# Interleaving the layer-1 attention projections (q halves with z pairs) and re-timing the gate, q and k preparation steps

A Trainium2 kernel in Tile, reviewed for correctness before it was run.

## The reference

~~~python
import jax, jax.numpy as jnp
from jax import lax
import numpy as np
D_MODEL = 2048
BATCH = 1
SEQ = 256
DEPTH = 2
GRID_W = 64
CTX_LEN = 256
N_MIXERS = 3
EXPAND = 2
D_BRANCH = EXPAND * D_MODEL
FNET_GROUPS = 16
FNET_GROUP_DIM = D_BRANCH // FNET_GROUPS
ATTN_HEAD_DIM = 64
ATTN_Q_HEADS = D_BRANCH // ATTN_HEAD_DIM
ATTN_KV_HEADS = 8
ATTN_GROUP = ATTN_Q_HEADS // ATTN_KV_HEADS
WINDOW = 128
ATTN_BLOCK = 128
ROPE_BASE = 10000.0
GMLP_CHUNK = 128
GMLP_GROUPS = 16
GMLP_GROUP_DIM = D_BRANCH // GMLP_GROUPS
EPS = 1e-6
NEG_INF = -1e30
kernel_name = 'hybrid_fnet_swa_gmlp_prefix_dit'
def _rmsnorm(x, g):
    x32 = x.astype(jnp.float32)
    y = x32 * lax.rsqrt(jnp.mean(x32 * x32, axis=-1, keepdims=True) + EPS)
    return (y * g.astype(jnp.float32)).astype(x.dtype)
def _layernorm(x, g, b):
    x32 = x.astype(jnp.float32)
    mu = jnp.mean(x32, axis=-1, keepdims=True)
    var = jnp.mean(jnp.square(x32 - mu), axis=-1, keepdims=True)
    y = (x32 - mu) * lax.rsqrt(var + EPS)
    return (y * g.astype(jnp.float32) + b.astype(jnp.float32)).astype(x.dtype)
def _rope_half(xp, pos):
    nf = xp.shape[-1] // 2
    inv = ROPE_BASE ** (-jnp.arange(nf, dtype=jnp.float32) / nf)
    ang = pos[:, None] * inv[None, :]
    cos = jnp.cos(ang)[None, :, None, :]
    sin = jnp.sin(ang)[None, :, None, :]
    x1, x2 = xp[..., :nf], xp[..., nf:]
    return jnp.concatenate([x1 * cos - x2 * sin, x1 * sin + x2 * cos], axis=-1)
def _axial_rope(x, rows, cols):
    half = x.shape[-1] // 2
    x32 = x.astype(jnp.float32)
    out = jnp.concatenate([_rope_half(x32[..., :half], rows), _rope_half(x32[..., half:], cols)], axis=-1)
    return out.astype(x.dtype)
def _fourier_branch(h, w_in, w_mix):
    b, n, _ = h.shape
    u, z = jnp.split(h @ w_in, 2, axis=-1)
    ug = u.reshape(b, n, FNET_GROUPS, FNET_GROUP_DIM).astype(jnp.float32)
    f = jnp.fft.fft2(ug, axes=(1, 3), norm='ortho').real.astype(h.dtype)
    f = jnp.einsum('bngc,gcd->bngd', f, w_mix).reshape(b, n, D_BRANCH)
    return f * jax.nn.silu(z)
def _gmlp_branch(h, w_in, w_s, b_s, ln_g, ln_b):
    b, n, _ = h.shape
    uv, z = jnp.split(h @ w_in, [2 * D_BRANCH], axis=-1)
    u, v = jnp.split(jax.nn.gelu(uv), 2, axis=-1)
    v = _layernorm(v, ln_g, ln_b)
    vc = v.reshape(b, n // GMLP_CHUNK, GMLP_CHUNK, GMLP_GROUPS, GMLP_GROUP_DIM)
    s = jnp.einsum('gst,bktgc->bksgc', w_s, vc) + b_s.T[:, :, None]
    return u * s.reshape(b, n, D_BRANCH) * jax.nn.silu(z)
def _attend_with_sink(q, k, v, sink, mask=None):
    s = jnp.einsum('bqhgd,bkhd->bhgqk', q, k).astype(jnp.float32) * (ATTN_HEAD_DIM ** -0.5)
    if mask is not None:
        s = jnp.where(mask, s, NEG_INF)
    sk = jnp.broadcast_to(sink.astype(jnp.float32)[None, :, :, None, None], s.shape[:-1] + (1,))
    p = jax.nn.softmax(jnp.concatenate([s, sk], axis=-1), axis=-1)[..., :-1]
    return jnp.einsum('bhgqk,bkhd->bqhgd', p.astype(v.dtype), v)
def _attention_branch(h, hc, w_in, sink, rows, cols, need_ctx):
    b, n, _ = h.shape
    lc = hc.shape[1]
    kvw = ATTN_KV_HEADS * ATTN_HEAD_DIM
    q, k, v, z = jnp.split(h @ w_in, [D_BRANCH, D_BRANCH + kvw, D_BRANCH + 2 * kvw], axis=-1)
    kc, vc = jnp.split(hc @ w_in[:, D_BRANCH:D_BRANCH + 2 * kvw], 2, axis=-1)
    kc = kc.reshape(b, lc, ATTN_KV_HEADS, ATTN_HEAD_DIM)
    vc = vc.reshape(b, lc, ATTN_KV_HEADS, ATTN_HEAD_DIM)
    sink = sink.reshape(ATTN_KV_HEADS, ATTN_GROUP)
    q = _axial_rope(q.reshape(b, n, ATTN_Q_HEADS, ATTN_HEAD_DIM), rows, cols)
    k = _axial_rope(k.reshape(b, n, ATTN_KV_HEADS, ATTN_HEAD_DIM), rows, cols)
    v = v.reshape(b, n, ATTN_KV_HEADS, ATTN_HEAD_DIM)
    nb = n // ATTN_BLOCK
    qb = q.reshape(b, nb, ATTN_BLOCK, ATTN_KV_HEADS, ATTN_GROUP, ATTN_HEAD_DIM)
    def band(t):
        tp = jnp.pad(t, ((0, 0), (ATTN_BLOCK, ATTN_BLOCK), (0, 0), (0, 0)))
        tp = tp.reshape(b, nb + 2, ATTN_BLOCK, ATTN_KV_HEADS, ATTN_HEAD_DIM)
        return jnp.concatenate([tp[:, :-2], tp[:, 1:-1], tp[:, 2:]], axis=2)
    kw, vw = band(k), band(v)
    q_off = jnp.arange(ATTN_BLOCK)
    k_off = jnp.arange(3 * ATTN_BLOCK) - ATTN_BLOCK
    ctx_mask = jnp.ones((ATTN_BLOCK, lc), dtype=bool)
    def block(args):
        qi, ki, vi, blk = args
        qpos = blk * ATTN_BLOCK + q_off
        kpos = blk * ATTN_BLOCK + k_off
        valid = (jnp.abs(qpos[:, None] - kpos[None, :]) <= WINDOW) & ((kpos >= 0) & (kpos < n))[None, :]
        mask = jnp.concatenate([valid, ctx_mask], axis=1)
        keys = jnp.concatenate([ki, kc], axis=1)
        vals = jnp.concatenate([vi, vc], axis=1)
        return _attend_with_sink(qi, keys, vals, sink, mask)
    o = lax.map(block, (jnp.moveaxis(qb, 1, 0), jnp.moveaxis(kw, 1, 0), jnp.moveaxis(vw, 1, 0), jnp.arange(nb)))
    y = jnp.moveaxis(o, 0, 1).reshape(b, n, D_BRANCH) * jax.nn.silu(z)
    if not need_ctx:
        return y, None
    qc = (hc @ w_in[:, :D_BRANCH]).reshape(b, lc, ATTN_KV_HEADS, ATTN_GROUP, ATTN_HEAD_DIM)
    zc = hc @ w_in[:, D_BRANCH + 2 * kvw:]
    oc = _attend_with_sink(qc, kc, vc, sink).reshape(b, lc, D_BRANCH)
    return y, oc * jax.nn.silu(zc)
def setup_inputs(seed: int = 0) -> dict:
    key = jax.random.key(seed)
    ks = jax.random.split(key, 18)
    n_of = [len(range(m, DEPTH, N_MIXERS)) for m in range(N_MIXERS)]
    kvw2 = 2 * ATTN_KV_HEADS * ATTN_HEAD_DIM
    def nrm(k, shape, s):
        return jax.random.normal(k, shape, jnp.float32) * s
    return {
        'x': nrm(ks[0], (BATCH, SEQ, D_MODEL), 1.0),
        'c': nrm(ks[1], (BATCH, D_MODEL), 1.0),
        'ctx': nrm(ks[2], (BATCH, CTX_LEN, D_MODEL), 1.0),
        'c_ctx': nrm(ks[3], (D_MODEL,), 1.0),
        'norm_g': 1.0 + nrm(ks[4], (DEPTH, D_MODEL), 0.02),
        'ada_w': nrm(ks[5], (DEPTH, D_MODEL, 3 * D_MODEL), 0.5 * D_MODEL ** -0.5),
        'ada_b': nrm(ks[6], (DEPTH, 3 * D_MODEL), 0.02),
        'w_out': nrm(ks[7], (DEPTH, D_BRANCH, D_MODEL), D_BRANCH ** -0.5),
        'fnet_w_in': nrm(ks[8], (n_of[0], D_MODEL, 2 * D_BRANCH), D_MODEL ** -0.5),
        'fnet_w_mix': nrm(ks[9], (n_of[0], FNET_GROUPS, FNET_GROUP_DIM, FNET_GROUP_DIM), FNET_GROUP_DIM ** -0.5),
        'attn_w_in': nrm(ks[10], (n_of[1], D_MODEL, 2 * D_BRANCH + kvw2), D_MODEL ** -0.5),
        'attn_sink': nrm(ks[11], (n_of[1], ATTN_Q_HEADS), 0.5),
        'gmlp_w_in': nrm(ks[12], (n_of[2], D_MODEL, 3 * D_BRANCH), D_MODEL ** -0.5),
        'gmlp_w_s': nrm(ks[13], (n_of[2], GMLP_GROUPS, GMLP_CHUNK, GMLP_CHUNK), GMLP_CHUNK ** -0.5),
        'gmlp_b_s': 1.0 + nrm(ks[14], (n_of[2], GMLP_GROUPS, GMLP_CHUNK), 0.02),
        'gmlp_ln_g': 1.0 + nrm(ks[15], (n_of[2], D_BRANCH), 0.02),
        'gmlp_ln_b': nrm(ks[16], (n_of[2], D_BRANCH), 0.02),
        'final_g': 1.0 + nrm(ks[17], (D_MODEL,), 0.02),
    }
def reference(x, c, ctx, c_ctx, norm_g, ada_w, ada_b, w_out, fnet_w_in, fnet_w_mix, attn_w_in, attn_sink,
              gmlp_w_in, gmlp_w_s, gmlp_b_s, gmlp_ln_g, gmlp_ln_b, final_g):
    n = x.shape[1]
    ROWS = n // GRID_W
    rows = jnp.repeat(jnp.arange(ROWS, dtype=jnp.float32), GRID_W)
    cols = jnp.tile(jnp.arange(GRID_W, dtype=jnp.float32), ROWS)
    xc = ctx
    for i in range(DEPTH):
        kind, j = i % N_MIXERS, i // N_MIXERS
        need_ctx = i < DEPTH - 1
        shift, scale, gate = jnp.split((jax.nn.silu(c) @ ada_w[i] + ada_b[i])[:, None, :], 3, axis=-1)
        h = _rmsnorm(x, norm_g[i]) * (1 + scale) + shift
        hc = None
        if need_ctx or kind == 1:
            shift_c, scale_c, gate_c = jnp.split(jax.nn.silu(c_ctx) @ ada_w[i] + ada_b[i], 3)
            hc = _rmsnorm(xc, norm_g[i]) * (1 + scale_c) + shift_c
        if kind == 0:
            y = _fourier_branch(h, fnet_w_in[j], fnet_w_mix[j])
            yc = _fourier_branch(hc, fnet_w_in[j], fnet_w_mix[j]) if need_ctx else None
        elif kind == 1:
            y, yc = _attention_branch(h, hc, attn_w_in[j], attn_sink[j], rows, cols, need_ctx)
        else:
            y = _gmlp_branch(h, gmlp_w_in[j], gmlp_w_s[j], gmlp_b_s[j], gmlp_ln_g[j], gmlp_ln_b[j])
            yc = (_gmlp_branch(hc, gmlp_w_in[j], gmlp_w_s[j], gmlp_b_s[j], gmlp_ln_g[j], gmlp_ln_b[j])
                  if need_ctx else None)
        x = x + gate * (y @ w_out[i])
        if need_ctx:
            xc = xc + gate_c * (yc @ w_out[i])
    return _rmsnorm(x, final_g)
_drawn_inputs = setup_inputs
def setup_inputs(seed=0):
    import zlib
    import numpy as np
    out = dict(_drawn_inputs(seed))
    spreads = {}
    factors = {'ctx': 4.084, 'norm_g': 8.0, 'ada_b': 4.499, 'attn_sink': 8.0, 'final_g': 2.823}
    for name, (base, spread) in spreads.items():
        noise = np.random.default_rng([zlib.crc32(name.encode()), seed]).standard_normal(out[name].shape)
        drawn = base * np.exp(spread * noise) if base else spread * noise
        out[name] = __import__('jax').numpy.asarray(drawn.astype(out[name].dtype))
    for name, factor in factors.items():
        out[name] = (out[name] * factor).astype(out[name].dtype)
    return out
~~~

## The kernel before

This version passed the check below.

Parts that the change does not touch are left out, as marked.

~~~python
from contextlib import ExitStack, contextmanager, nullcontext
import numpy as np
import concourse.bass as bass
import concourse.tile as tile
from concourse import mybir
from concourse._compat import with_exitstack
from concourse.masks import make_identity
F32 = mybir.dt.float32
F32R = mybir.dt.float32r
F16 = mybir.dt.float16
AF = mybir.ActivationFunctionType
ALU = mybir.AluOpType
AX = mybir.AxisListType
P = 128
D = 2048
KT = D // P
DB = 4096
NB = DB // P
N = 256
G = 16
GD = 256
EPS = 1e-6
PS = 32768.0
# ... lines 24 to 26 left out
def tile_dit(ctx: ExitStack, tc: tile.TileContext, a: dict, out: bass.AP):
    nc = tc.nc
    V, S, PE, GP = nc.vector, nc.scalar, nc.tensor, nc.gpsimd
    const = ctx.enter_context(tc.tile_pool(name="const", bufs=1))
    rawp = ctx.enter_context(tc.tile_pool(name="raw", bufs=3))
    wsp = ctx.enter_context(tc.tile_pool(name="ws", bufs=6))
    actp = ctx.enter_context(tc.tile_pool(name="act", bufs=33))
    pp = ctx.enter_context(tc.tile_pool(name="ps", bufs=8, space=bass.MemoryType.PSUM))
    dram = ctx.enter_context(tc.tile_pool(name="dram", bufs=1, space=bass.MemoryType.DRAM))
    sp_engine = mybir.EngineType.SP
    def psum():
        return pp.tile([P, 512], F32, tag="ps", name="ps")
    def raw(src, q=None):
        t = rawp.tile([P, D], F32, tag="raw", name="raw")
# ... lines 41 to 44 left out
    def act(dt=F32):
        return actp.tile([P, 512], dt, tag="act", name="act")
    def cload(name, shape, q=None, pool=const):
        t = pool.tile(shape, F32, tag=name, name=name)
# ... lines 49 to 54 left out
    def half_split(t, i):
        h = wsp.tile([P, 1024], F32R, tag="ws", name="wh")
        l = wsp.tile([P, 1024], F32R, tag="ws", name="wl")
        split(h, l, t[:, i * 1024 : (i + 1) * 1024])
        return h, l
    def tiny(dt=F32, n=1, tag="tn"):
        return adap.tile([P, n], dt, tag=tag, name="tn", bufs=12 if tag == "tn" else 3)
    def squares(t, c):
        for i in range(2):
            junk = actp.tile([P, 1024], BF16, tag="act", name="sq")
# ... lines 65 to 108 left out
    def split16(t, i, up):
        w = wsp.tile([P, 2, 1024], F16, tag="ws", name="wf")
# ... lines 111 to 120 left out
    def rsqrt(pool, src, w, tag, ahead=None, high=None):
        v = pool.tile([P, w], F32, tag=tag + "v", name=tag + "v")
        t = pool.tile([P, w], F32, tag=tag + "s", name=tag + "s")
        r = pool.tile([P, w], F32, tag=tag + "r", name=tag + "r")
# ... lines 125 to 136 left out
    ident = const.tile([P, P], F32, name="ident")
    make_identity(nc, ident)
    ones = const.tile([P, 1], F32, name="ones")
    GP.memset(ones, 1.0)
    mhalf, pow_end = const.tile([P, 4], F32, name="mhalf"), [None]
# ... lines 142 to 147 left out
    gs0 = const.tile([P, KT, 2], F32, name="gs0")
    sh0 = const.tile([P, KT, 2], F32, name="sh0")
    gt0 = const.tile([P, KT, 2], F32, name="gt0")
    gs1 = const.tile([P, KT, 2], F32, name="gs1")
    sh1 = const.tile([P, KT, 2], F32, name="sh1")
    gt1 = const.tile([P, KT, 1], F32, name="gt1")
# ... lines 154 to 160 left out
    def fold_uh(v, g, kh):
        m = wsp.tile([P, 8, 127], F32, tag="ws", name="wm")
        fold_end[0] = V.tensor_tensor(m, v[:, :, 0, :], v[:, :, 1, :], op=ALU.subtract).ins
        if g < 2:
            t = wsp.tile([P, 8, 127], F32, tag="ws", name="wp")
            V.tensor_tensor(t, v[:, :, 0, :], v[:, :, 1, :], op=ALU.add)
            return t, m
        if kh == 0 and g > 2:
            V.tensor_tensor(v[:, :, 0, :], v[:, :, 0, :], v[:, :, 1, :], op=ALU.add)
        else:
# ... lines 171 to 173 left out
    def split_part(nm, t):
        l = wfp.tile([P, 8, 127], F32R, tag="wf", name=f"w{nm}l")
        h = wfp.tile([P, 8, 127], F32R, tag="wf", name=f"w{nm}h")
# ... lines 177 to 181 left out
    adap = lay0.enter_context(tc.tile_pool(name="ada", bufs=1))
    r_bc = adap.tile([P, 512], F32, name="r_bc")
    c32 = adap.tile([P, KT, 32], F32, name="c32")
    onesb = adap.tile([P, P], BF16, name="onesb")
    GP.memset(onesb, 1.0)
    nrm = adap.tile([P, 42], F32, name="nrm")
# ... lines 188 to 193 left out
    sx = sta.enter_context(tc.tile_pool(name="sx", reuse_waits="tile", bufs=1))
    with tc.tile_pool(name="st", reuse_waits="tile", bufs=1, side="right") as st:
        xn = [sx.tile([P, D], F32, name=f"xn{t}") for t in range(4)]
        for t in range(4):
            nc.sync.dma_start(xn[t], a["x2"][t * P : (t + 1) * P, :])
        ss = st.tile([P, 4], F32, name="ss")
        rr = st.tile([P, 4], F32, name="rr")
        f0 = st.tile([P, KT, 2], F32, name="f0")
        sh16 = st.tile([P, KT, 2], F32, name="sh16")
        dump = st.tile([P, D], F32, tag="raw2", name="dump", bufs=2)
        sxd = std.enter_context(tc.tile_pool(name="sxd", reuse_waits="tile", bufs=1, side="right"))
        dm = sxd.tile([P, 2, N], F32, name="dm")
        nc.scalar.dma_start(dm, a["dmat"])
        dh = sxd.tile([P, 4, N], F32R, name="dh")
        dl = sxd.tile([P, 4, N], F32R, name="dl")
# ... lines 209 to 215 left out
        def raw_st(src, until, slots=7, kind=None):
            slot = min([r for r in ring[:slots] if kind in (None, r[0])], key=lambda r: r[1])
            slot[1] = until
            if slot[0] == "raw":
                return raw(src)
            t = (st if slot[0] == "raw2" else sxd).tile([P, D], F32, tag=slot[0], name=slot[0], bufs=2)
# ... lines 222 to 240 left out
        def ada_rows():
            rows = st.tile([P, 512], F32, tag="rows", name="rows")
# ... lines 243 to 266 left out
        def x_split(nb, ss_=(0, 1)):
            for s in ss_:
                hl = [wsp.tile([P, 1024], F32R, tag="ws", name=n_) for n_ in ("xh", "xl")]
# ... lines 270 to 308 left out
        def u_step(g, nm, k):
            c0, c1 = dict(m=(128, 256), p=(0, 130))[nm]
            if k == 0:
                if nm == "m" and g < 2:
                    if not both:
                        both.append(psum())
# ... lines 315 to 319 left out
            h, l = hx[k]
            return mm3(ou[g][nm], wh[:, k % 8, :], wl[:, k % 8, :], h[:, :, c0:c1], l[:, :, c0:c1], k == 0 and (g, nm) != (1, "m"), k == KT - 1 and (g, nm) != (0, "m"))
        def sp_step(k):
            if k == 0:
# ... lines 324 to 343 left out
        def opening_step(p):
# ... lines 345 to 376 left out
            if us_:
                for k in us_:
                    dft_unit(k, (1,))
                    evac_dft(k)
            elif p > 6 and fl[1]:
                fill_pe(fl[1])
            for k in range(8):
                if k // 4 * 4 + 2 == p:
                    scale_hx(k)
            if p % 4 == 0 and p:
                fix_f0(p // 4 - 1)
        uload = {4: (0, 0), 6: (1, 0), 7: (0, 1)}
# ... lines 389 to 392 left out
        wfp = us.enter_context(tc.tile_pool(name="wfp", reuse_waits="tile", bufs=8))
# ... lines 394 to 404 left out
        ua = us.enter_context(tc.tile_pool(name="ua", reuse_waits="tile", bufs=2))
        m_end = [None] * 3
        def load_m(g):
            m = ua.tile([P, 2, GD], F32, tag="m", name="m", bufs=1)
            nc.scalar.dma_start(m, a["wm"][g])
            mt = wsp.tile([P, 2, GD], F32, tag="ws", name="mt")
            lr = ua.tile([P, 2, GD], F32R, tag="ml", name="ml")
            mh = ua.tile([P, 2, GD], F32R, tag="mh", name="mh")
# ... lines 413 to 424 left out
            pqh = ua.tile([P, 512], F32R, tag="pqh", name="pqh")
            pql = ua.tile([P, 512], F32R, tag="pql", name="pql")
            split(pqh, pql, o)
            sp = ua.tile([96, GD], F32R, tag="sp", name="sp")
# ... lines 429 to 431 left out
        cst = ua.tile([P, 4, P], F32, name="cst", bufs=1)
        nc.scalar.dma_start(cst, a["cst"])
        ch = ua.tile([P, 4, P], F32R, name="ch", bufs=1)
        cl = ua.tile([P, 4, P], F32R, name="cl", bufs=1)
        mk = cload("mk", [96, G], nc.scalar, adap)
        wsr = wsp.tile([P, 512], F32, tag="ws", name="wsr")
# ... lines 438 to 450 left out
        spw = wsp.tile([P, 1024], F32R, tag="ws", name="spw")
# ... lines 452 to 484 left out
        def split_ws(nm, t):
            l = wsp.tile([P, 8, 127], F32R, tag="ws", name=f"w{nm}l")
            h = wsp.tile([P, 8, 127], F32R, tag="ws", name=f"w{nm}h")
            split(h, l, t)
            return h, l
        def fold_2(kh, nm):
# ... lines 491 to 494 left out
            m = wsp.tile([P, 8, 127], F32, tag="ws", name="wm")
# ... lines 496 to 538 left out
    fd = [dram.tile([P, 512], F32, name=f"fd{b}") for b in range(NB)]
    up = us.enter_context(tc.tile_pool(name="up", reuse_waits="tile", bufs=2))
# ... lines 541 to 546 left out
    asp = up.tile([96, 2, 130], F32R, name="asp", bufs=1)
    ea = adap.tile([P, 1], F32, name="ea")
    def h_bound(gs, sh, short=True):
        m = adap.tile([P, 2], F32, name="hm")
# ... lines 551 to 560 left out
    for g in range(G):
        for j in {13: (8, 9), 14: (10, 11)}.get(g, (g - 5,) if 5 <= g < 13 else ()):
            t = up.tile([P, 1024], F32, name="pz", tag="pz", bufs=1)
# ... lines 564 to 598 left out
        if g == 0:
            am = []
            for i in range(2):
                mh = up.tile([P, 2, P], F32R, name=f"mh{i}", bufs=1)
                ml = up.tile([P, 2, P], F32R, name=f"ml{i}", bufs=1)
# ... lines 604 to 649 left out
        ph = up.tile([127, 2, 130], F32R, tag="aph", name="aph")
        pl = up.tile([127, 2, 130], F32R, tag="apl", name="apl")
        split(ph, pl, oa["p"])
        evacs.append((last_cast[0], last_sub[0]))
        def mix(g=g, mh=mh, ml=ml, ph=ph, pl=pl, pqh=pqh, pql=pql, sp=sp):
            for db in range(2):
# ... lines 656 to 664 left out
                gsb = up.tile([P, 2, P], F32, tag="gsb", name="gsb")
                S.copy(gsb, gv)
                ft = up.tile([P, 2, N], F32, tag="ft", name="ft")
# ... lines 668 to 683 left out
    def ada_jobs():
        for pieces in ((0,), (1, 2, 3)):
            for kh in range(2):
                cb = adap.tile([P, 2, 1024], F32, tag="cb", name="cb")
                with tc.issue_after(hs_end[2]):
                    nc.gpsimd.dma_start(cb, a["crow"][:, kh].broadcast_to([P, 2, 1024]))
                with tc.issue_after(hs_end[1]):
                    S.activation(cb, cb, AF.Silu)
                order = [(i, fg) for i in pieces for fg in range(8)]
                if kh == 1 and len(pieces) == 3:
                    thirds = [(3, fg) for fg in range(8)]
                    order = order[:4] + [o for pair in zip(order[4:12], thirds) for o in pair] + order[12:16]
                if True:
                    for i, fg in order:
                        for f in range(2):
                            q = slice(f * 1024, f * 1024 + 1024)
                            if f == 0:
                                wf = adat.tile([P, 1024], F32, tag="zr", name="zr", bufs=2)
                                nc.sync.dma_start(wf, a["adw"][i, kh, fg][:, q])
                            else:
                                wf = wsp.tile([P, 1024], F32, tag="ws", name="wa")
                                nc.gpsimd.dma_start(wf, a["adw"][i, kh, fg][:, q])
                            for s in range(2 if i < 3 else 1):
                                V.tensor_tensor_reduce(junk if s == 0 and i < 3 else wf, wf, cb[:, s], 1.0, 0.0, ALU.mult, ALU.add, acc[:, i, kh, fg * 2 + f, s : s + 1])
                        if kh == 1 and fg == 7:
                            ada_done(i)
                        yield
# ... lines 711 to 714 left out
    adat = lay0.enter_context(tc.tile_pool(name="adat", bufs=1))
    junk = adat.tile([P, 1024], F32, name="junk")
    acc = adat.tile([P, 4, 2, KT, 2], F32, name="acc")
    scn = adat.tile([P, 108], F32, name="scn")
# ... lines 719 to 763 left out
    with tc.tile_pool(name="yp", reuse_waits="tile", bufs=32) as ypool:
        ys = []
        for b in range(NB):
            y = ypool.tile([P, 512], F32, tag="y", name="y")
# ... lines 768 to 770 left out
        def make_hs(k):
            xt = act()
            hs_end[2] = nc.gpsimd.dma_start(xt, a["xT"][:, k, :]).ins
            hl = actp.tile([P, 1024], F16, tag="act", name="act")
# ... lines 775 to 784 left out
        def y_split0(i):
            for j in range(2):
                k = i % 16 * 2 + j
                if k < 28:
                    if i < 16:
                        t = (ypool if k > 1 else actp).tile([P, 1024], F16, tag="y" if k > 1 else "act", name="y")
# ... lines 791 to 799 left out
        if True:
# ... lines 801 to 841 left out
            for b in range(4, NB):
# ... lines 843 to 852 left out
                for k in range(KT):
                    if k == 1 and b + 1 < NB:
                        with tc.issue_after(r):
                            sc[b + 1] = weight_scale(sb[b + 1], ea)
# ... lines 857 to 896 left out
        hbd = dram.tile([P, 2], F32, name="hbd")
# ... lines 898 to 921 left out
        for i in range(32):
# ... lines 923 to 957 left out
            for j, b in [(j, b) for b in range(8) for j in range(2)] if edge else [(j, b) for j in range(2) for b in range(8)]:
                q = slice(b * P, (b + 1) * P)
                last = i == 31 and (j, b) == (1, 7)
                if last:
                    sums.append(psum())
# ... lines 963 to 965 left out
                with tc.issue_after(st_end[0]) if last else nullcontext():
                    e = mm3(o[b], w[j][0][:, q], w[j][1][:, q], *yy[i, j], kg + j == 0, kg * 2 + j == NB - 1)
                if kg == 15 and j == 1:
                    evac0(sw * 8 + b, o[b])
    V.tensor_reduce(yq[:, 16:17], scn[:, 4:22], axis=AX.X, op=ALU.add)
    fine = yq[:, 31:32].bitcast(I32)
    x1d = dram.tile([2, P, D], F32, name="x1d")
    gated = dram.tile([1, D], F32, name="gated")
    kd = dram.tile([2, 4, P, 512], F32, name="kd")
# ... lines 975 to 984 left out
    ssum = [const.tile([P, 4], F32, name=f"ssum{i}") for i in range(2)]
    for d, b in zip(ssum, sums):
        V.tensor_reduce(d, b.rearrange("p (i t c) -> p t i c", i=2, t=4)[:, :, :, 0], axis=AX.X, op=ALU.add)
    r4h = const.tile([P, 4], F32R, name="r4h")
    r4l = const.tile([P, 4], F32R, name="r4l")
# ... lines 990 to 992 left out
    with tc.issue_after(st_end[0]):
        o = psum()
        PE.transpose(o[0:KT, 0:P], gt1.rearrange("p k s -> p (k s)"), ident)
        gr = const.tile([KT, P], F32, name="gr")
# ... lines 997 to 1002 left out
    for t in range(4):
        for i, rp in enumerate((r4h, r4l)):
            bc_end = PE.matmul(r_ps[t // 2][:, t % 2 * P : (t % 2 + 1) * P], rp[:, t : t + 1].broadcast_to([P, P]), identr, start=i == 0 and t % 2 == 0, stop=i == 1 and t % 2 == 1).ins
    with tc.issue_after(bc_end):
        x1_turn(1, 2)
    lay0.close()
    l1c = ctx.enter_context(tc.tile_pool(name="l1c", reuse_waits="tile", bufs=1))
# ... lines 1010 to 1012 left out
    nsink = l1c.tile([P, 64], F32, name="nsink")
    V.tensor_scalar(nsink, sink, -1.0, None, op0=ALU.mult)
    V.tensor_scalar(sink, sink, -float(np.log(PS)), None, op0=ALU.add)
    def roped(dst, src, tb, pool, tag="rt", eng=V, tab=rope):
        t2 = pool.tile([P, 512], F32, tag=tag, name="rt")
# ... lines 1018 to 1025 left out
    with tc.tile_pool(name="h1", reuse_waits="tile", bufs=12) as h1p:
        hz, zx = [], []
        v01, vs = [], []
        dsc = h1p.tile([P, 8], F32, name="dsc", bufs=1)
        ksc = h1p.tile([P, 7], F32, name="ksc", bufs=1)
        kx, ku, hdn = (ksc[:, c : c + 1] for c in (4, 5, 6))
        sqs1 = h1p.tile([P, 8, 2], F32, name="sqs1", bufs=1)
        ident16 = h1p.tile([P, P], F16, name="ident16", bufs=1)
        S.copy(ident16, ident)
        kT = []
        with tc.tile_pool(name="kvp", reuse_waits="tile", bufs=2) as kvp:
            ends = []
            oner = kvp.tile([P, P], F32R, name="oner", bufs=1)
            S.activation(oner, ident, AF.Identity, bias=1.0, scale=0.0)
            for k in range(KT):
                if k % 2 == 0:
                    zx.append(h1p.tile([P, 1024], F16, tag="h1", name="hzx"))
                z2 = zx[k // 2][:, k % 2 * 512 : k % 2 * 512 + 512], kvp.tile([P, 512], F16, tag="hz", name="hz", bufs=16)
                t = kvp.tile([P, 512], F32, tag="ht", name="ht")
# ... lines 1045 to 1061 left out
            scn = kvp.tile([P, 27], F32, name="scn", bufs=1)
# ... lines 1063 to 1069 left out
            def loads2(n):
                for j in [next(scans1) for _ in range(n)]:
                    t = kvp.tile([P, 1024], F32, tag="pz", name="pz", bufs=4)
# ... lines 1073 to 1131 left out
            dn = [actp.tile([P, 4, 2, 64], F32, tag="act", name="dn") for _ in range(2)]
            for i in range(2):
                V.tensor_scalar(dn[i].bitcast(I32), ex[:, i * N : (i + 1) * N].rearrange("p (h d) -> p h d", d=64).unsqueeze(2).broadcast_to([P, 4, 2, 64]), 23, None, op0=ALU.logical_shift_left)
            for tb in range(4):
                t = vs[tb][0]
                va = actp.tile([P, 8, P], F16, tag="act", name="v")
# ... lines 1138 to 1142 left out
        def layer1_f32(sl):
            xt = [sl.tile([P, D], F32, name=f"xt{tb}") for tb in range(2)]
            hT = sl.tile([P, KT, N], F32, name="hT")
            yT = sl.tile([P, NB, N], F32, name="yT")
            kv = [sl.tile([P, 4, 512], F32, name=f"kv{i}") for i in range(2)]
            tab = sl.tile([P, 2, 2, 64], F32, name="tab")
            s1 = sl.tile([P, 2], F32, name="s1")
            sm = sl.tile([P, 3], F32, name="sm", bufs=2)
# ... lines 1151 to 1154 left out
            for tb in range(2):
                nc.sync.dma_start(xt[tb], x1d[tb])
                n = rawp.tile([P, D], F32, tag="raw", name="raw")
# ... lines 1158 to 1163 left out
            def head(h, r, q, kT, v, oo):
                pT = wsp.tile([P, 4, N], F32, tag="ws", name="pT")
                for tb in range(2):
                    o = psum()
                    PE.matmul(o, q[r, tb * P : (tb + 1) * P], kT[r, :], start=True, stop=True)
                    m = sl.tile([P, 3], F32, tag="sm", name="m", bufs=2)
# ... lines 1170 to 1182 left out
            for hk in range(8):
# ... lines 1184 to 1189 left out
                qT = wsp.tile([P, 4, N], F32, tag="ws", name="qT")
# ... lines 1191 to 1197 left out
                two = actp.tile([P, 4, 2, 64], F32, tag="act", name="two")
# ... lines 1199 to 1219 left out
            for nm, kn, c0, cn in (("wo1a", 4, 0, 1), ("wo1b", 2, 512, 2), ("wo1c", 4, 1536, 1)):
                o = [[psum() for _ in range(cn)] for _ in range(2)]
                for kg in range(NB // kn):
                    w = wsp.tile([P, 1024], F32, tag="ws", name="w"), wsp.tile([P, 1024], F32, tag="ws", name="w")
# ... lines 1224 to 1237 left out
            for tb in range(2):
                n = rawp.tile([P, D], F32, tag="raw", name="raw")
# ... lines 1240 to 1245 left out
        with tc.tile_pool(name="at", reuse_waits="tile", bufs=2) as at:
# ... lines 1247 to 1253 left out
            def y_split(k):
                t = act(F32R) if k < 8 else (h1p if k < 28 else fin[0]).tile([P, 512], F32R, tag="h1" if k < 28 else "ys", name="ys", bufs=12 if k < 28 else 4)
# ... lines 1256 to 1275 left out
            def y_half(j):
                t = fin[0].tile([P, 1024], F16, tag="yf", name="yf", bufs=12)
# ... lines 1278 to 1283 left out
            def w_scaled(t, i):
                h, l = (wsp.tile([P, 1024], F32R, tag="ws", name=n_) for n_ in ("wh", "wl"))
# ... lines 1286 to 1289 left out
            def o1_step(k, os_, wh, wl):
                while len(yh) <= min(k + 4, NB - 1) and (len(yh) < 28 or fin):
                    y_split(len(yh))
                for tb in range(2):
# ... lines 1294 to 1305 left out
                for j in range(4):
                    PE.transpose(o[:, j * P : (j + 1) * P], dn[half][:, j].rearrange("p c d -> p (c d)"), ident)
                V.tensor_scalar(dsc[:, half * 4 : half * 4 + 4], o[:, 0::P], dnk, dnk, op0=ALU.mult, op1=ALU.mult)
            def prep_kk(hk):
                kkh = at.tile([P, 512], F16, tag="kkh", name="kkh")
                kkl = at.tile([P, 512], F16, tag="kkl", name="kkl")
                b = (hk % 2) * 64
                src = kT[hk // 2][b : b + 64, :]
                for c in (0, 64):
                    S.copy(kkh[c : c + 64, :], src)
                for c in (0, 64):
                    (GP if hk else V).tensor_tensor(kkl[c : c + 64, :], src, kkh[b : b + 64, :], op=ALU.subtract)
                kk[hk] = (kkh, kkl)
            def q_squares(hk, oq):
                sq = at.tile([P, 2, 3], F32, tag="sq", name="sq")
                qt = at.tile([P, 8, 2, P], F16, tag="qt", name="qt")
                qq[hk] = qt, sq[:, :, 2]
                qw[hk] = oq, sq, [act(), act()]
                for tb in range(2):
                    S.activation(act(), oq[tb], AF.Square, scale=dnk, accum_out=sqs1[:, hk, tb : tb + 1])
            def q_scale(hk):
                x, up, sc = (qw[hk][1][:, :, c] for c in range(3))
                V.tensor_scalar(x, sqs1[:, hk], 2.0**-70, None, op0=ALU.max)
                V.tensor_scalar(x.bitcast(I32), x.bitcast(I32), 24, 23, op0=ALU.logical_shift_right, op1=ALU.logical_shift_left)
                V.tensor_scalar(up.bitcast(I32), x.bitcast(I32), -1.0, 204.0 * 2**23, op0=ALU.mult, op1=ALU.add)
                V.tensor_scalar(sc.bitcast(I32), x.bitcast(I32), kx.bitcast(I32), -30.0 * 2**23 - 2.0**31, op0=ALU.add, op1=ALU.add)
            def q_rope(hk, tb):
                roped(qw[hk][2][tb], qw[hk][0][tb], tb, actp, "act")
            def q_parts(hk, tb):
                qt, qr, up = qq[hk][0], qw[hk][2][tb], qw[hk][1][:, tb, 1:2]
                f = actp.tile([P, 1024], F16, tag="act", name="fq")
                S.activation(f[:, 0:512], qr, AF.Copy, scale=up)
                V.scalar_tensor_tensor(f[:, 512:1024], qr, up, f[:, 0:512], op0=ALU.mult, op1=ALU.subtract)
                if hk:
                    nc.sync.dma_start_transpose(qt[:, :, tb, :], f)
                else:
                    pe_turn(qt, f, tb)
            def pe_turn(ft, f, tb):
                o = pp.tile([P, 8, P], F16, tag="ps", name="ps")
                for j in range(8):
                    pe_last[0] = PE.transpose(o[:, j, :], f[:, j * P : (j + 1) * P], ident16).ins
                return (S.copy if tb == 0 else V.tensor_copy)(ft[:, :, tb, :], o).ins
            pe_last, chain = [None], {}
            @contextmanager
            def in_order():
                traced = nc.cur_bb.bb.instructions
                n = len(traced)
                yield
                for i in traced[n:]:
                    if i.engine in (last_cast[0].engine, last_sub[0].engine, sp_engine):
                        if i.engine in chain:
                            tc.add_manual_dep(i, chain[i.engine], mybir.DependencyInfo(mybir.DependencyClass.NoSync, mybir.DependencyReason.DATA), reason="issue_after")
                        chain[i.engine] = i.name
            order = [("q", 0)]
            for hk in range(8):
                if hk < 7:
                    order.append(("q", hk + 1))
                order += [("z", b) for b in range(hk * 4, hk * 4 + 4)]
            srcs = [(kind, n, i) for kind, n in order for i in range(4 if kind == "q" else 1)]
            ulist = [(kind, n, i * 2 + j) for kind, n, i in srcs for j in range(2)] + [("o", n, 0) for n in range(14)]
            wq_, rt, wt, oq_, oz_ = {}, {}, {}, {}, {}
            def load(r):
                if r < len(srcs):
                    kind, n, i = srcs[r]
                    rt[r] = raw(a["wq"][n, i] if kind == "q" else a["wz1"][n])
                elif r < len(srcs) + 7:
                    rt[r] = raw(a["wo1a"][r - len(srcs)])
            def wtile(j, w, dt):
                if j % 4 == 3:
                    return at.tile([P, w], dt, tag="wx", name="wx", bufs=2)
                return wsp.tile([P, w], dt, tag="ws", name="wf")
            def cast(r):
                if r < len(srcs):
                    h, l = wtile(r, D, F16), wtile(r, D, F16)
                    last_cast[0] = S.activation(h, rt[r], AF.Copy, scale=upk).ins
                    wt[r] = h, l
            def sub(r):
                if r < len(srcs):
                    h, l = wt[r]
                    last_sub[0] = V.scalar_tensor_tensor(l, rt[r], upk, h, op0=ALU.mult, op1=ALU.subtract).ins
                    load(r + 3)
            def o_split(u):
                n = ulist[u][1]
                h, l = (wtile(n, 1024, F32R) for _ in range(2))
                split(h, l, rt[len(srcs) + n // 2][:, n % 2 * 1024 : n % 2 * 1024 + 1024])
                wt["o", n] = h, l
                if n % 2:
                    load(len(srcs) + n // 2 + 3)
            def emit_unit(p):
                if p >= len(ulist):
                    return
                kind, n, i = ulist[p]
                with tc.issue_after(pe_last[0]) if pe_last[0] else nullcontext():
                    if kind == "o":
                        if n == 0:
                            oA.extend([psum(), psum()])
                        h, l = wt.pop(("o", n))
                        for j in range(2):
                            pe_last[0] = o1_step(n * 2 + j, oA, *(t[:, j * 512 : (j + 1) * 512] for t in (h, l)))
                        return
                    h, l = (t[:, p % 2 * 1024 : p % 2 * 1024 + 1024] for t in wt[p // 2])
                    if kind == "q":
                        if i == 0:
                            oq_[n] = [psum(), psum()]
                        for j in range(2):
                            k = i * 2 + j
                            q = slice(j * 512, (j + 1) * 512)
                            for tb in range(2):
                                t = hz[k][0]
                                pe_last[0] = mm3(oq_[n][tb], t[:, tb * P : (tb + 1) * P], t[:, N + tb * P : N + (tb + 1) * P], h[:, q], l[:, q], k == 0, k == KT - 1)
                    else:
                        if (n % 2, i) == (0, 0):
# ... lines 1418 to 1423 left out
            def gate(m):
                th = at.tile([P, 512], F32, tag="th", name="th", bufs=2)
# ... lines 1426 to 1431 left out
            def stage_s(b):
# ... lines 1433 to 1436 left out
                mx, sm, es = (at.tile([P, 2, 2], F32, tag=n_, name=n_) for n_ in ("mx", "sm", "es"))
                so = {}
                for tb in range(2):
                    for hh in range(2):
                        so[hh, tb] = psum()
                    for n, (jj, kx_) in enumerate(((j, kkh), (4 + j, kkh), (j, kkl))):
                        for hh in range(2):
                            r = slice(hh * 64, hh * 64 + 64)
# ... lines 1445 to 1448 left out
                for tb in range(2):
                    for hh in range(2):
                        pt[hh, tb] = at.tile([P, 512], F32, tag="p", name="p", bufs=4)
# ... lines 1452 to 1458 left out
                ft = [at.tile([P, 8, 2, P], F16, tag="ft", name="ft", bufs=4) for _ in range(2)]
                fs = {}
                for tb in range(2):
                    for hh in range(2):
                        if b < 31:
                            f = at.tile([P, 1024], F16, tag="f", name="f", bufs=4)
                        else:
                            f = actp.tile([P, 1024], F16, tag="act", name="f")
                            fs[hh, tb] = f
                        s1 = sm[:, hh, tb : tb + 1]
                        fa = S.activation(f[:, 0:512], pt[hh, tb], AF.Copy, scale=s1).ins
                        f_last[:] = fa, V.scalar_tensor_tensor(f[:, 512:1024], pt[hh, tb], s1, f[:, 0:512], op0=ALU.mult, op1=ALU.subtract).ins
                        if b < 31:
                            nc.sync.dma_start_transpose(ft[hh][:, :, tb, :], f)
                yield ft, fs
            def stage_o(blk, pair):
                hk = blk // 4
                if blk % 2 == 0:
                    obs[blk // 2] = psum()
                oo = obs[blk // 2][:, blk % 2 * N : blk % 2 * N + N]
                steps = [(kb, c, j) for kb in range(4) for c, j in ((0, kb), (64, kb), (0, 4 + kb))]
                for n, (kb, c, j) in enumerate(steps):
                    for hh, ft in enumerate(pair):
                        pe_last[0] = PE.matmul(oo[hh * 64 : hh * 64 + 64, :], v01[kb][:, hk, c : c + 64], ft[:, j, :, :].rearrange("p t q -> p (t q)"), start=n == 0, stop=n == len(steps) - 1).ins
            qw = {}
            for r in range(3):
                load(r)
            for r in range(6):
                cast(r)
                sub(r)
                emit_unit(r * 2)
                if r == 1:
                    for hp in range(4):
                        k_turn(hp)
                if r == 2:
                    for half in range(2):
                        d_turn(half)
                    with tc.issue_after(last_cast[0]):
                        prep_kk(0)
                emit_unit(r * 2 + 1)
                if r == 3:
                    q_squares(0, oq_[0])
                    q_rope(0, 0)
                    q_scale(0)
                    q_rope(0, 1)
            for tb in range(2):
                q_parts(0, tb)
            for r in (6, 7):
                cast(r)
                sub(r)
            cast(8)
            pts = {}
            for b in range(33):
                p = 12 + 4 * b
                hk = b // 4
                with in_order():
                    if b % 4 in (2, 3) and b < 32:
                        gate(hk * 2 + b % 4 - 2)
                    if b == 31:
                        out_scale()
                    if b < 32:
                        with tc.issue_after(pe_last[0]):
                            st_ = stage_s(b)
                            next(st_)
                    if b % 2 and b > 2:
                        emit_y((b - 3) // 2)
                    if b % 4 == 3 and hk < 7:
                        q_parts(hk + 1, 1)
                    if b < 32:
                        next(st_)
                    while len(yh) < {27: 6, 28: 12, 29: 16, 30: 20, 31: 28}.get(b, 0):
                        y_split(len(yh))
                    if p + 4 < 128:
                        sub(p // 2 + 2)
                    elif p + 4 < len(ulist):
                        o_split(p + 4)
                    if b < 32:
                        pts[b] = next(st_)
                    if p + 4 < 128:
                        cast(p // 2 + 3)
                        sub(p // 2 + 3)
                        cast(p // 2 + 4)
                    else:
                        for u in range(p + 5, min(p + 8, len(ulist))):
                            o_split(u)
                    if b % 4 == 1 and hk < 7:
                        q_squares(hk + 1, oq_[hk + 1])
                        q_rope(hk + 1, 0)
                        q_scale(hk + 1)
                    if b % 4 == 2 and hk < 7:
                        q_rope(hk + 1, 1)
                        q_parts(hk + 1, 0)
                        prep_kk(hk + 1)
                    if b % 2 and 4 < b < 28:
                        y_sums(min((b - 3) // 2, 12))
                    for u in range(4 if b < 32 else 1):
                        emit_unit(p + u)
                    if b:
                        ft, fs = pts.pop(b - 1)
                        if fs:
                            with tc.issue_after(pe_last[0]):
                                for (hh, tb), f in fs.items():
                                    turned[tb] = pe_turn(ft[hh], f, tb)
                            emit_unit(p + 1)
                        with tc.issue_after(pe_last[0]):
                            stage_o(b - 1, ft)
                    if b == 32:
                        emit_y(15)
            kg1[0] = 14
        with tc.tile_pool(name="fin", reuse_waits="tile", bufs=1) as fp:
            fin.append(fp)
            gbc = fp.tile([P, D], F32, name="gbc")
            nc.gpsimd.dma_start(gbc, gated.broadcast_to([P, D]))
            x2 = [[], []]
            def x2_load(c):
                for tb in range(2):
                    x2[tb].append(act())
                    nc.gpsimd.dma_start(x2[tb][c], x1d[tb, :, c * 512 : (c + 1) * 512])
            x2_load(0)
            fg = fp.tile([P, D], F32, name="fg")
            nc.gpsimd.dma_start(fg, a["fg"].broadcast_to([P, D]))
            ss = fp.tile([P, 9], F32, name="ss")
            sum_end = [None]
            def evac(tb, cb, o, c0=0, c1=512, col=None, square=True):
                col = tb * 4 + cb if col is None else col
                q, qx = slice(cb * 512 + c0, cb * 512 + c1), slice(c0, c1)
                t, x = act()[:, 0 : c1 - c0], x2[tb][cb][:, qx]
                V.tensor_tensor(t, o[:, qx], gbc[:, q], op=ALU.mult)
                sum_end[0] = V.tensor_tensor(x, x, t, op=ALU.add).ins
                if square:
                    S.activation(t, x, AF.Square, accum_out=ss[:, col : col + 1])
                if cb < 3:
                    GP.tensor_tensor(x, x, fg[:, q], op=ALU.mult)
            with tc.issue_after(f_last[0]), tc.issue_after(f_last[1]):
                for j in range(3):
                    y_half(j)
            def first_rest():
                for k in range(28, NB, 2):
                    w = w1_next()
                    for i in range(2):
                        o1_step(k + i, oA, *(t[:, i * 512 : (i + 1) * 512] for t in w))
                S.activation(gbc[:, 512:], gbc[:, 512:], AF.Copy, scale=dn1)
                for tb in range(2):
                    evac(tb, 0, oA[tb])
            smp = [act() for _ in range(2)]
            for d, w in zip(smp, (a["wq"].rearrange("h g p c -> p (h g) c"), a["wz1"].rearrange("n p c -> p n c"))):
                nc.gpsimd.dma_start(d.rearrange("p (n c) -> p n c", c=16), w[:, :, 0:16])
            def check():
                m = fp.tile([P, 64], F32, name="wm")
                c = fp.tile([P, 4], F32, name="ck")
                for i, d in enumerate(smp):
                    S.activation(d, d, AF.Square)
                    V.tensor_reduce(m[:, i * 32 : i * 32 + 32], d.rearrange("p (n c) -> p n c", c=16), axis=AX.X, op=ALU.add)
# ... lines 1612 to 1649 left out
            def finish(tb):
                s2, v, t2, r = (fp.tile([P, 1], F32, tag=n_, name=n_, bufs=2) for n_ in ("s2", "fv", "ft", "fr"))
# ... lines 1652 to 1661 left out
                wide = rawp.tile([P, D], F32, tag="raw", name="wide")
                for c, c0, c1 in ((2, 0, 256), (0, 0, 512), (2, 256, 512), (3, 0, 512), (1, 0, 512)):
# ... lines 1664 to 1674 left out
                    else:
                        S.activation(t, t, AF.Copy, scale=r)
                    (nc.scalar if tb and c == 1 else nc.sync).dma_start(out[tb * P : (tb + 1) * P, q], t)
            held = []
            for kg in range(8):
# ... lines 1680 to 1684 left out
                else:
                    w = []
                    for i in range(2):
                        if kg * 2 + i < 13:
                            for j in range(2):
# ... lines 1690 to 1697 left out
                                hl = actp.tile([P, 1024], F16, tag="act", name="wf")
# ... lines 1699 to 1724 left out
    with tc.If(rv == 0), tc.tile_pool(name="sl", bufs=1) as sl:
# ... lines 1726 to 1803 left out
_OUT = (N, D)
def kernel(**inputs):
# ... lines 1806 to 1810 left out
    aps = {k: nc.dram_tensor(f"in_{k}", v.shape, F32, kind="ExternalInput").ap() for k, v in arrays.items()}
    out = nc.dram_tensor("out_0", _OUT, F32, kind="ExternalOutput").ap()
# ... lines 1813 to 1817 left out
~~~

## The change

The change spreads each kv group's q projection over two separate pairs of weight rows, with a pair of z rows after each, so the PE, cast and evacuation load alternates evenly from block to block. Each gate is issued at the start of the block after its z pair ends, through a map `zend` derived from the unit list. The q squares, the first rope and the scale move to the third block of a group, where the second rope already was. The first `q_parts` call moves to the fourth block, where the second already was, and `prep_kk` moves up to the second block.

~~~diff
--- before.py
+++ after.py
@@ -1355,14 +1355,14 @@
                     if i.engine in (last_cast[0].engine, last_sub[0].engine, sp_engine):
                         if i.engine in chain:
                             tc.add_manual_dep(i, chain[i.engine], mybir.DependencyInfo(mybir.DependencyClass.NoSync, mybir.DependencyReason.DATA), reason="issue_after")
                         chain[i.engine] = i.name
-            order = [("q", 0)]
+            srcs = [("q", 0, i) for i in range(4)]
             for hk in range(8):
-                if hk < 7:
-                    order.append(("q", hk + 1))
-                order += [("z", b) for b in range(hk * 4, hk * 4 + 4)]
-            srcs = [(kind, n, i) for kind, n in order for i in range(4 if kind == "q" else 1)]
+                for j in range(2):
+                    srcs += [("q", hk + 1, j * 2 + i) for i in range(2) if hk < 7]
+                    srcs += [("z", hk * 4 + j * 2 + i, 0) for i in range(2)]
+            zend = {(r * 2 + 1 - 12) // 4: n // 2 for r, (kind, n, _) in enumerate(srcs) if kind == "z" and n % 2}
             ulist = [(kind, n, i * 2 + j) for kind, n, i in srcs for j in range(2)] + [("o", n, 0) for n in range(14)]
             wq_, rt, wt, oq_, oz_ = {}, {}, {}, {}, {}
             def load(r):
                 if r < len(srcs):
@@ -1511,10 +1511,10 @@
             for b in range(33):
                 p = 12 + 4 * b
                 hk = b // 4
                 with in_order():
-                    if b % 4 in (2, 3) and b < 32:
-                        gate(hk * 2 + b % 4 - 2)
+                    if b - 1 in zend:
+                        gate(zend[b - 1])
                     if b == 31:
                         out_scale()
                     if b < 32:
                         with tc.issue_after(pe_last[0]):
@@ -1522,8 +1522,9 @@
                             next(st_)
                     if b % 2 and b > 2:
                         emit_y((b - 3) // 2)
                     if b % 4 == 3 and hk < 7:
+                        q_parts(hk + 1, 0)
                         q_parts(hk + 1, 1)
                     if b < 32:
                         next(st_)
                     while len(yh) < {27: 6, 28: 12, 29: 16, 30: 20, 31: 28}.get(b, 0):
@@ -1540,15 +1541,14 @@
                         cast(p // 2 + 4)
                     else:
                         for u in range(p + 5, min(p + 8, len(ulist))):
                             o_split(u)
-                    if b % 4 == 1 and hk < 7:
+                    if b % 4 == 2 and hk < 7:
                         q_squares(hk + 1, oq_[hk + 1])
                         q_rope(hk + 1, 0)
                         q_scale(hk + 1)
-                    if b % 4 == 2 and hk < 7:
                         q_rope(hk + 1, 1)
-                        q_parts(hk + 1, 0)
+                    if b % 4 == 1 and hk < 7:
                         prep_kk(hk + 1)
                     if b % 2 and 4 < b < 28:
                         y_sums(min((b - 3) // 2, 12))
                     for u in range(4 if b < 32 else 1):
~~~

## The check

The check is the build for the chip, then a run in the instruction-level simulator with its race detector on. The run must end, and the outputs must be finite and agree with the reference within bounds. The ways it can end:

A. it passes
B. a data race: two accesses to the same memory (SBUF, PSUM or DRAM) that nothing orders, a PSUM bank conflict among them
C. a semaphore race: a wait that different increments can meet, or an increment or clear that is not ordered with a wait and can change what the wait sees
D. deadlock or hang: instructions wait on each other for ever, whether the build finds the cycle, the simulator stops, or the run times out
E. NaN or inf turns up in an output or on the way
F. wrong values: finite, but they differ from the reference by more than the check allows
G. a read of memory that was never written or still holds another tile's data, or an access out of bounds
H. the build refuses the kernel: no space, an operand or instruction that the hardware rules do not allow, or a check of the builder such as low-precision accumulation
I. the chip stops the program with an error

## The review, before the run

**New order.** `srcs` still has 64 rows: r0–3 are q0, then (q,q,z,z) pairs up to r59, then z28–31 at r60–63. Block b consumes rows 6+2b and 7+2b. `ulist` still has 128 q/z units plus 14 "o" units, so the `p + 4 < 128` tests remain right. The tuples index `a["wq"][n, i]` with i = 0..3 and `a["wz1"][n]` as before.

**q path, safe.** q1 ends at b=1, q2 at b=5 and q7 at b=25. `q_squares(hk + 1, ...)` runs at b%4==2, one block later. `q_scale` precedes both `q_parts`, which run at b%4==3, before `stage_s` of the next group. `qt` and `sq` need two buffers: the tile from two groups back was last read by `stage_s(4hk-1)`.

**k path, safe.** `prep_kk(hk+1)` at b=4hk+1 needs a second `kkh`/`kkl` slot. The previous holder of that slot was finished at b=4hk-1.

**PSUM, 8 banks.** The count is four `so`, two `oq`, one `oz` and one `obs`, which makes eight at worst.
- At b%4==2, `cast(p // 2 + 4)` needs the weight slots of row 6+2b, so units p and p+1 must run before `q_squares` can release `oq`.
- Those units are z units needing one bank. With at most 4+2+1 = 7 banks held, one remains, so there is no cycle there.
- Interleaved q and z groups sit in different banks, so their start flags do not disturb each other. The Trainium skill's PSUM page confines the clear to one 2 KiB bank.

**Weight and raw slots, safe.** `wtile(r, ...)` and `load(r + 3)` depend only on the row index, so their pattern is unchanged.

**act slots.** Two roped tiles and two `fq` tiles may now overlap at b%4==3. A count from the visible code (13 y, 4 v, 4 q tiles, 6 splits near b=27) stays below 33.

**Gate timing, the place of least trust.** `zend` is {0:0, 2:1, 4:2, ..., 26:13, 27:14, 28:15}. In steady state `gate(m)` runs at b=2m+1 and `emit_y(m)` at b=2m+3, so a gate result is live together with only one neighbour. The tail breaks that spacing because the last four z rows have no q rows between them.
- `gate(13)` is at b=27, `gate(14)` at b=28 and `gate(15)` at the top of b=29.
- `emit_y(12)` is at b=27, `emit_y(13)` at b=29 but traced after the gate, and `emit_y(14)` at b=31.
- So when `gate(15)` starts, results 13 and 14 are both unconsumed and a third is asked for.

The old timing put gates 14 and 15 at b=30 and b=31 and never had more than two results live. The gate tile is `th = at.tile([P, 512], F32, tag="th", name="th", bufs=2)`.

If the gate value stays in `th` (or in any two-slot tag of `at`) until `emit_y`, the first write of the third tile needs `emit_y(13)` to have run. `in_order()` chains every ScalarE and VectorE instruction in traced order. The gate's VectorE product depends on its ScalarE write and stands ahead of `emit_y(13)` in the VectorE chain. The ScalarE write waits for a slot, the slot waits for `emit_y(13)`, and `emit_y(13)` waits for the gate's product. That is a cycle the build would report.

If the product goes into an `act` tile instead, `th` is only scratch and the tail is harmless. The body of `gate` is not shown. Two slots being exactly the old maximum makes the held reading somewhat likelier.

**Order, data and numerics.** `gate(m)` always follows its z units and precedes `emit_y(m)`. No operand, scale or accumulation order within a group changes. Tile derives the waits, and the added orderings are NoSync edges on one engine, so races are unlikely.

Chances: A 0.40, B 0.01, C 0.01, D 0.51, E 0.01, F 0.02, G 0.01, H 0.03, I 0.00.

Forecast: D

## The result

The version deadlocked.

~~~text
DeadlockException: Deadlock detected!
Tile th_16241 (needed by I-16242, InstActivation from kernel.py::1426) is waiting for a slot of tag 'th' (without tag= or offset=, a tile's tag is its name) of pool 'at' (bufs=2); all of that tag's slots are held by th_15809, th_16026.
Tile ps_16381 (needed by I-16382, InstMatmult from kernel.py::1482) is waiting for a slot of tag 'ps' (without tag= or offset=, a tile's tag is its name) of pool 'ps' (bufs=8); all of that tag's slots are held by ps_16001, ps_16120, ps_16247, ps_16248, ps_16257, ps_16258, ps_16331, ps_16332.
If the tiles on a line above must be live at the same time, raise bufs= for their tag or give some of them another tag.
  line 1813, in kernel: with tile.TileContext(nc, schedule_with_timeline_sim=True) as tc:
~~~

## The repair

A later version passed the same check. Against the failing version:

~~~diff
--- before.py
+++ after.py
@@ -1416,19 +1416,19 @@
                     else:
                         if (n % 2, i) == (0, 0):
                             oz_[n // 2] = psum()
                         o = oz_[n // 2][:, n % 2 * N : n % 2 * N + N]
                         for k in range(i * 8, i * 8 + 8):
                             q = slice((k % 8) * P, (k % 8 + 1) * P)
                             t = hz[k][0]
                             pe_last[0] = mm3(o, h[:, q], l[:, q], t[:, 0:N], t[:, N : 2 * N], k == 0, k == KT - 1)
             def gate(m):
-                th = at.tile([P, 512], F32, tag="th", name="th", bufs=2)
+                th = at.tile([P, 512], F32, tag="th", name="th", bufs=3)
                 S.activation(th, oz_[m], AF.Tanh, scale=hdn)
                 V.scalar_tensor_tensor(th, th, 1.0, oz_.pop(m), op0=ALU.add, op1=ALU.mult)
                 szs[m] = th
             def emit_y(m):
                 y1.append(act())
                 V.scalar_tensor_tensor(y1[m], obs.pop(m), dsc[:, m // 2 : m // 2 + 1], szs.pop(m), op0=ALU.mult, op1=ALU.mult)
             def stage_s(b):
                 hk, j = b // 4, b % 4
                 kkh, kkl = kk[hk]
~~~

## Why

**The fault.** The gates were re-timed, but the buffer for their results and the schedule of their reader stayed as they were. `gate(m)` writes `th`, a tag with `bufs=2`. The repair's context shows `szs[m] = th`, and that `emit_y(m)` reads it through `szs.pop(m)`. A `th` slot is therefore held from the gate until `emit_y(m)`.

**Arithmetic.** The z rows of group hk < 7 end at r = 7+8hk and r = 11+8hk, which gives keys 4hk and 4hk+2 in `zend`. From m = 1 to m = 13, `gate(m)` runs at b = 2m+1, and `emit_y(m-1)` runs later in the same trip. Two results are live, and both slots are full.

The group hk = 7 has no q rows, because of `if hk < 7`. Its pairs end at r61 and r63, which gives keys 27 and 28. The tail is then gate(13) at b=27, gate(14) at b=28 and gate(15) at b=29. `emit_y((b - 3) // 2)` is unchanged, so `emit_y(13)` is in b=29, after gate(15). Before the change, gates 14 and 15 were fixed to b=30 and b=31, and two slots sufficed.

**The cycle, in code order at b=29.**
- gate(15)'s `S.activation` comes first. It is the first write of a third `th` and needs the slot of result 13.
- gate(15)'s VectorE product follows and reads what that activation writes.
- `emit_y(13)` comes later in the trip. It is the reader that would free result 13.

`in_order()` chains each VectorE instruction of the trip to the one traced before it. So `emit_y(13)` waits for gate(15)'s product, the product waits for the activation, and the activation waits for `emit_y(13)`.

**The tool's first line.** Line 1426 is the gate's activation. The holders th_15809 and th_16026 are the results of gates 13 and 14, and th_16241 is the tile of gate 15.

**The PSUM line is a consequence.** Line 1482 is the matmul of `stage_o`. The tile numbers can be counted out, taking `mm3` as three matmuls, which fits.
- ps_16001 is `obs[13]`: the 24 matmuls of `stage_o(26)` follow it and end just before th_16026.
- ps_16120 is `oz_[15]`: 96 z matmuls and 24 of `stage_o(27)` lead to th_16241.
- ps_16247, ps_16248, ps_16257 and ps_16258 are the four `so` of `stage_s(29)`.
- ps_16331 and ps_16332 are the pair `oA`. The 48 matmuls of four "o" units follow them.
- ps_16381 is then `obs[14]`, in `stage_o(28)`.

`oz_[15]` waits for gate(15) to read it. `obs[13]` waits for `emit_y(13)`. The score banks wait for readers traced after gate(15) on the chained engines. The `oA` pair is held until `first_rest` evacuates it, after the loop. So the banks cannot empty while gate(15) is stuck.

**The repair.** `bufs=3` is its only change. Results 13, 14 and 15 are the three live at once, and no gate follows. The activation gets a slot without waiting for `emit_y(13)`, so the cycle is gone. This cures the fault, because the third slot is real storage for a result that is really live. The PSUM pool was left at 8, and the version passed, so the second line needed no repair of its own.

The moved `q_parts`, `q_squares`, `q_rope` and `prep_kk` calls remain as changed and have nothing to do with the failure.

**Not settled.** Tracing `emit_y` ahead of the gate in a trip should let two slots do (not run). Whether the build would have found an order without the edges of `in_order()` is also not shown (not run).

## On a chip

The build stops, so no program reaches a chip. If the same order and waits were emitted, ScalarE and VectorE would wait on each other and the kernel would hang: the Trainium skill's page "Debugging Trainium Hangs" lists an unsatisfiable set of waits as a cause. That is reasoning from the code and that page (not run).

## The review in hindsight

The review was right in both letter and cause. What decided it was working `zend` through to its end instead of stopping at the steady state: "when `gate(15)` starts, results 13 and 14 are both unconsumed and a third is asked for". It then closed the cycle through the VectorE chain of `in_order()`. It hung the verdict on whether the gate value stays in `th`, which the printed code did not show. The observation that two slots equal the old maximum tipped it the right way, and `szs[m] = th` confirms it.

One gap lies in the PSUM paragraph: "four `so`, two `oq`, one `oz` and one `obs`, which makes eight at worst". That counts the middle of the loop and leaves out `oA`. In the stuck build at b=29 the holders are four `so`, the two `oA` banks, `oz_[15]` and `obs[13]`, and `obs[14]` waits for a slot. In code order gate(15) and `emit_y(13)` would free two of these banks before `obs[14]` is asked for, so eight banks are enough there. Applying the same trip-by-trip count to the tail would have shown that the release of its banks runs through gate(15). The verdict did not suffer, because that line of the message follows from the `th` cycle.

## What to carry to other kernels

When a producer is re-timed and its consumer is not, list for every trip which results are live and compare the largest count with `bufs`. Do the last trips separately, since a pattern that loses part of its work at the end can bring producers closer together. Where instructions of one engine are chained in traced order, it is a cycle when an instruction ahead of the reader that frees a slot waits for that slot, itself or through a result that it reads from another engine. In a message with several waiting tiles, look for the one whose cycle closes by itself: here one more slot for `th` also cleared the PSUM wait.
